# A change to a kernel

A Trainium2 kernel in Tile for eight cores. Each change is traced through the code before it is run; then its result is given, and at the end why.

## The inputs

From the reference program:

~~~python
D_MODEL = 1024
BATCH = 1
SEQ = 256
DEPTH = 2
D_FF = 2816
NORM_EPS = 1e-6
HY_WIDTH = D_MODEL // 4
HY_ORDER = 2
HY_SHORT = 3
HY_BANDS = 16
HY_EMB = 1 + 2 * HY_BANDS
HY_FILTER_HIDDEN = 64
HY_FAST_DECAY_PCT = 0.3
HY_SLOW_DECAY_PCT = 1.5
HY_DECAY_TARGET = 1e-2
HY_DECAY_SHIFT = 0.0
HY_IN = (HY_ORDER + 1) * HY_WIDTH
MLA_HEADS = 4
MLA_QK_NOPE = 128
MLA_QK_ROPE = 64
MLA_V_HEAD = 128
MLA_Q_LORA = D_MODEL // 4
MLA_KV_LORA = D_MODEL // 8
MLA_WIDTH = MLA_HEADS * MLA_V_HEAD
ROPE_BASE = 10000.0
Q_BLOCK = 128
GLA_HEADS = 4
GLA_WIDTH = D_MODEL // 4
GLA_KEY = GLA_WIDTH // 2
GLA_DK = GLA_KEY // GLA_HEADS
GLA_DV = GLA_WIDTH // GLA_HEADS
GLA_GATE_RANK = 16
GLA_GATE_NORM = 16.0
GLA_CHUNK = 64
MIX_WIDTH = HY_WIDTH + MLA_WIDTH + GLA_WIDTH
IN_SPLITS = (HY_IN, MLA_Q_LORA, MLA_KV_LORA, MLA_QK_ROPE, GLA_KEY, GLA_KEY, GLA_WIDTH, GLA_GATE_RANK, GLA_GATE_RANK, GLA_WIDTH)
IN_WIDTH = sum(IN_SPLITS)
kernel_name = 'hybrid_hyena_mla_gla_macaron_encoder'
~~~

The reference program's inputs, by name, type and shape, before any split over the cores:

~~~text
x: bfloat16 [1, 256, 1024]
ffn1_norm: bfloat16 [2, 1024]
ffn1_w_gate: bfloat16 [2, 1024, 2816]
ffn1_w_up: bfloat16 [2, 1024, 2816]
ffn1_w_down: bfloat16 [2, 2816, 1024]
mix_norm: bfloat16 [2, 1024]
w_in: bfloat16 [2, 1024, 2016]
hy_conv_w: bfloat16 [2, 3, 768]
hy_conv_b: bfloat16 [2, 768]
hy_filt_w1: bfloat16 [2, 33, 64]
hy_filt_b1: bfloat16 [2, 64]
hy_filt_freq1: bfloat16 [2, 64]
hy_filt_w2: bfloat16 [2, 64, 64]
hy_filt_b2: bfloat16 [2, 64]
hy_filt_freq2: bfloat16 [2, 64]
hy_filt_w3: bfloat16 [2, 64, 1024]
hy_skip: bfloat16 [2, 2, 256]
hy_out_norm: bfloat16 [2, 256]
mla_q_norm: bfloat16 [2, 256]
mla_w_uq: bfloat16 [2, 256, 768]
mla_kv_norm: bfloat16 [2, 128]
mla_w_ukv: bfloat16 [2, 128, 1024]
mla_out_norm: bfloat16 [2, 512]
gla_w_gate_fwd: bfloat16 [2, 16, 128]
gla_b_gate_fwd: bfloat16 [2, 128]
gla_w_gate_bwd: bfloat16 [2, 16, 128]
gla_b_gate_bwd: bfloat16 [2, 128]
gla_head_norm: bfloat16 [2, 64]
w_out: bfloat16 [2, 1024, 1024]
ffn2_norm: bfloat16 [2, 1024]
ffn2_w_gate: bfloat16 [2, 1024, 2816]
ffn2_w_up: bfloat16 [2, 1024, 2816]
ffn2_w_down: bfloat16 [2, 2816, 1024]
final_norm: bfloat16 [1024]
~~~

## The kernel

This version passes the check below. Parts that the changes do not touch are left out, as marked.

~~~python
import math
import numpy as np
import ml_dtypes
import concourse.bass as bass
from concourse import mybir
BF = mybir.dt.bfloat16
F32 = mybir.dt.float32
H16 = mybir.dt.float16
A = mybir.AluOpType
AF = mybir.ActivationFunctionType
AX = mybir.AxisListType
RG = [list(range(8))]
EPS = 1e-6
ALL8 = ("core_a", "core_b", "hbm")
LNEXP = "natural_log_exp_and_others"
SILU = "silu_and_others"
S = 256
TWO = {"XG", "ST", "xs", "xg", "g1", "s1", "u1", "sq", "st", "Rb", "h0", "h1", "h2"}
CH = ((0, 128), (128, 128), (256, 96))
def input_shard_spec():
    return {
        "ffn1_w_gate": (None, None, ALL8),
        "ffn1_w_up": (None, None, ALL8),
        "ffn1_w_down": (None, None, ALL8),
        "ffn2_w_gate": (None, None, ALL8),
        "ffn2_w_up": (None, None, ALL8),
        "ffn2_w_down": (None, None, ALL8),
        "w_out": (None, None, ALL8),
        "mla_w_uq": (None, None, ("core_a", "core_b")),
        "mla_w_ukv": (None, None, ("core_a", "core_b")),
    }
def _consts():
# ... lines 33 to 38 left out
    F = np.concatenate([fa, fb], 1)
    tile_rows = lambda m: m.reshape(-1, 128, m.shape[1]).transpose(1, 0, 2).reshape(128, -1)
    s = np.arange(256)
    TF = (s[:, None] <= s[None, :]) / 16.0
    TB = (s[:, None] >= s[None, :]) / 16.0
# ... lines 44 to 51 left out
        for H in range(2):
# ... lines 53 to 59 left out
    BIG = 30000.0
# ... lines 61 to 69 left out
    for T in range(2):
# ... lines 71 to 81 left out
        X = slice(128 * (1 - T), 128 * (1 - T) + 128)
# ... lines 83 to 96 left out
        rc = np.zeros((256, 2, 4))
# ... lines 98 to 100 left out
        rc = rc.reshape(2, 128, 2, 4).transpose(1, 0, 2, 3)
# ... lines 102 to 112 left out
    win = np.exp(-tt[:, None] * deltas[None, :])
# ... lines 114 to 127 left out
    def __init__(self, base, chain=()):
        self.base, self.chain = base, chain
    def __getitem__(self, k):
        return Ref(self.base, self.chain + (("i", (k,), {}),))
    def _call(self, name, a, k):
        return Ref(self.base, self.chain + ((name, a, k),))
    def rearrange(self, *a, **k):
        return self._call("rearrange", a, k)
    def unsqueeze(self, *a, **k):
        return self._call("unsqueeze", a, k)
    def to_broadcast(self, *a, **k):
        return self._call("to_broadcast", a, k)
    def region(self):
        if self.chain and self.chain[0][0] == "i":
            k = self.chain[0][1][0]
            return k if isinstance(k, tuple) else (k,)
        return ()
    def resolve(self):
        x = self.base.get()
        for name, a, k in self.chain:
            x = x[a[0]] if name == "i" else getattr(x, name)(*a, **k)
        return x
class Cell:
    def __init__(self, real=None, dt=None):
        self.real, self.dt, self.ops, self.writes = real, dt, [], []
        self.psum = dt is not None
    def get(self):
        return self.real
def _span(i):
    if isinstance(i, int):
        return i, i + 1
    if isinstance(i, slice) and i.step is None:
        if all(v is None or isinstance(v, int) for v in (i.start, i.stop)):
            return i.start or 0, 1 << 30 if i.stop is None else i.stop
    return 0, 1 << 30
def _overlap(a, b):
    for i, j in zip(a, b):
        (a0, a1), (b0, b1) = _span(i), _span(j)
        if a1 <= b0 or b1 <= a0:
            return False
    return True
class Node:
    def __init__(self, idx, eng):
        self.idx, self.eng, self.calls, self.deps, self.cells, self.hooks, self.done = idx, eng, [], set(), [], [], False
        self.names = []
class Recorder:
    def __init__(self, engines, new_bank):
        self.engines, self.new_bank = engines, new_bank
        self.nodes, self.brk, self.count = [], True, 0
    def engine(self, name):
        return RecEngine(self, name)
    def add(self, eng, method, args, kw):
        outs = [v for k, v in kw.items() if k == "accum_out"]
        ins = [v for k, v in kw.items() if k not in ("accum_out", "out") and isinstance(v, Ref)]
        outs.append(kw["out"] if "out" in kw else args[0])
        ins += [v for v in (args if "out" in kw else args[1:]) if isinstance(v, Ref)]
        n = self.nodes[-1] if self.nodes else None
        if not (eng == "PE" and not self.brk and n is not None and n.eng == "PE" and n.calls and n.calls[-1][4][-1].base is outs[-1].base):
            n = Node(len(self.nodes), eng)
            self.nodes.append(n)
        self.brk = False
        for r in ins:
            for m, w in r.base.writes:
                if m is not n and _overlap(r.region(), w.region()):
                    n.deps.add(m.idx)
        for r in outs:
            for m, w in r.base.writes:
                if m is not n and _overlap(r.region(), w.region()):
                    n.deps.add(m.idx)
            r.base.writes.append((n, r))
        for r in ins + outs:
            if n not in r.base.ops:
                r.base.ops.append(n)
                n.cells.append(r.base)
        n.calls.append((eng, method, args, kw, outs))
        return n
    def emit(self, order, pad):
        for i in order:
            n = self.nodes[i]
            assert all(self.nodes[d].done for d in n.deps), (i, n.deps)
            for c in n.cells:
                if c.psum and c.real is None:
                    self.new_bank(c)
            val = lambda v: v.resolve() if isinstance(v, Ref) else v
            for eng, method, args, kw, _ in n.calls:
                r = getattr(self.engines[eng], method)(*[val(v) for v in args], **{k: val(v) for k, v in kw.items()})
# ... lines 214 to 216 left out
            if i in pad:
                self.warm(pad[i], 256)
            n.done, n.seq = True, self.count
            self.count += 1
class RecEngine:
    def __init__(self, rec, name):
        self.rec, self.name = rec, name
    def __getattr__(self, method):
        return lambda *a, **k: self.rec.add(self.name, method, a, k)
ORDER = (
    (
# ... lines 228 to 245 left out
PAD = (
# ... lines 247 to 249 left out
LOG = []
def kernel(tc, ins, outs):
    nc = tc.nc
    V, AC, PE, PL = nc.vector, nc.scalar, nc.tensor, nc.gpsimd
    pid = nc.partition_id()
    T = pid & 1
# ... lines 256 to 260 left out
    FH = {}
    def ld(**kw):
        if FH.get("hold") is not None:
            FH["hold"].append(kw)
            return None
        issued.append(nc.sync.dma_start(**kw))
        return issued[-1]
# ... lines 268 to 274 left out
    ):
        banks = [None] * 7
        turn = [0]
        def bank_tile(b, dt):
            return pp.tile([128, 512 if dt == F32 else 1024], dt, name=f"ps{b}", tag=f"ps{b}", bufs=1)
        def ps(dt=F32):
            turn[0] = (turn[0] + 1) % 7
            return bank_tile(turn[0], dt)
        def at(shape, dt, name, **kw):
            kw.setdefault("bufs", 2 if name in TWO else 1)
            return ap.tile(shape, dt, name=name, tag=name, **kw)
        xt = wp.tile([128, 2, 1024], BF, name="xt")
        for t in range(2):
            (ld, ld2)[t](out=xt[:, t, :], in_=ins["x"][0, t * 128 : t * 128 + 128, :])
        xo = wp.tile([128, 2, 128], BF, name="xo")
        cb = wp.tile([128, 896], BF, name="cb")
        ld2(out=cb[:, 0:128], in_=cb_d[:, 0:128])
        ident = cb[:, 0:128]
        Fm = wp.tile([128, 2, 512], H16, name="Fm")
        Gb_ = wp.tile([128, 2, 256], H16, name="Gb")
        K4_ = wp.tile([128, 4, 2, 2, 2, 32], F32, name="K4")
        cs = wp.tile([24, 896], BF, name="cs")
        GS = cs[0:4, 0:128]
        SEL = cs[:, 128:640].rearrange("p (c m) -> p c m", c=4)
        def cum(d, H, c0, n):
            return cb[:, bass.ds(c0 + (256 + 384 * d - 128 * H), n)]
        g0 = wp.tile([128, 8], BF, name="g0")
        ld2(out=g0[:], in_=ins["ffn1_norm"][0].rearrange("(k p) -> p k", p=128))
        ld(out=xo[:], in_=ins["x"][0, :, bass.ds(pid * 128, 128)].rearrange("(t p) d -> p t d", p=128))
        def load_gu(nm, l, parts=(0, 1, 2, 3)):
            if (nm, l) not in FH:
                FH[nm, l] = [wp.tile([128, 8, 352], BF, name=f"{nm}{t}{l}", tag="w" + t, bufs=2) for t in "gu"]
            for i in parts:
                k = slice(4 * (i // 2), 4 * (i // 2) + 4)
                r = slice(512 * (i // 2), 512 * (i // 2) + 512)
                src = ins[nm + ("_w_gate", "_w_up")[i % 2]]
                ld(out=FH[nm, l][i % 2][:, k, :], in_=src[l, r, :].rearrange("(k p) c -> p k c", p=128))
            return FH[nm, l]
        def load_d(nm, l, parts=(0, 1, 2), wd=None):
            if wd is None:
                wd = wp.tile([128, 3072], BF, name=f"{nm}d{l}", tag="wd", bufs=2)
            src = ins[nm + "_w_down"][l].rearrange("(R f) c -> f R c", R=8)
            pair = ins[nm + "_w_down"][l].rearrange("(R f) c -> R f c", R=8)[:, 0:256, :].rearrange("R (p j) c -> p R (j c)", j=2)
            for c in parts:
                if c < 2:
                    dst = wd[:, 1024 * c : 1024 * c + 1024].rearrange("p (R f) -> p R f", R=4)
                    ld(out=dst, in_=pair[:, 4 * c : 4 * c + 4, :])
                else:
                    ld(out=wd[0:96, 2048:3072].rearrange("p (R c) -> p R c", R=8), in_=src[256:352])
            return wd
        def gu_cols(wt, k, c):
            return wt[:, k, c:256:2] if c < 2 else wt[:, k, 256:352]
        def d_rows(wd, c, r):
            return wd[:, 256 * r + 128 * c : 256 * r + 128 * c + 128] if c < 2 else wd[0:96, 2048 + 128 * r : 2176 + 128 * r]
        gu = {}
        dn = {}
        mixw = [dict(), dict()]
        own = bass.ds(pid * 128, 128)
        own32 = bass.ds(pid * 32, 32)
        def cols2(nm, name, sl=None, n=128, p0=0):
            v = wp.tile([128, 2], BF, name=name)
            src = ins[nm][:, sl] if sl is not None else ins[nm][:, :]
            ld(out=v[p0 : p0 + n, :], in_=src.rearrange("l p -> p l"))
            for l in range(2):
                mixw[l][name] = v[:, l : l + 1]
        def load_filt():
            w1 = wp.tile([33, 2, 64], BF, name="fw1")
            nc.gpsimd.dma_start(out=w1[:], in_=ins["hy_filt_w1"][:, :, :].rearrange("l a b -> a l b"))
            nc.gpsimd.dma_start(out=zt[:], in_=z_d[:, :])
            w2 = wp.tile([128, 64], BF, name="fw2")
            nc.gpsimd.dma_start(out=w2[:], in_=ins["hy_filt_w2"][:, :, :].rearrange("l a b -> (l a) b"))
            bfv = wp.tile([128, 4], BF, name="fb")
            for j, nm in enumerate(("hy_filt_b1", "hy_filt_freq1", "hy_filt_b2", "hy_filt_freq2")):
                nc.gpsimd.dma_start(out=bfv[:, j : j + 1], in_=ins[nm][:, :].rearrange("l a -> (l a)").unsqueeze(1))
            return w1, w2, bfv
        def load_small_a():
            cols2("mla_kv_norm", "kv_g")
            qg = wp.tile([128, 2, 2], BF, name="qg")
            ld(out=qg[:], in_=ins["mla_q_norm"][:, :].rearrange("l (k p) -> p l k", p=128))
            hsl = bass.ds(hd * 32, 32)
            ld(out=wz[0:16, :, 0:32], in_=ins["gla_w_gate_fwd"][:, :, hsl].rearrange("l a b -> a l b"))
            ld(out=wz[16:32, :, 32:64], in_=ins["gla_w_gate_bwd"][:, :, hsl].rearrange("l a b -> a l b"))
            ld(out=wz[32:33, :, 0:32], in_=ins["gla_b_gate_fwd"][:, hsl].unsqueeze(0))
            ld(out=wz[32:33, :, 32:64], in_=ins["gla_b_gate_bwd"][:, hsl].unsqueeze(0))
            for l in range(2):
                mixw[l].update(q_g=qg[:, l, :], wuq_raw=wuq[:, l], kv=wukv[:, l, :], wz=wz[:, l, :])
        def load_uq(l):
            ld(out=wuq[:, l], in_=ins["mla_w_uq"][l].rearrange("(k p) c -> p k c", p=128))
        def load_ukv(l):
            ld(out=wukv[:, l, :], in_=ins["mla_w_ukv"][l])
        def load_conv():
            cw = wp.tile([96, 2, 3], BF, name="cw")
            cbi = wp.tile([96, 2], BF, name="cbi")
            for j in range(3):
                sl = bass.ds(pid * 32 + j * 256, 32)
                for l in range(2):
                    nc.gpsimd.dma_start(out=cw[32 * j : 32 * j + 32, l, :], in_=ins["hy_conv_w"][l, :, sl].rearrange("a b -> b a"))
                nc.gpsimd.dma_start(out=cbi[32 * j : 32 * j + 32, :], in_=ins["hy_conv_b"][:, sl].rearrange("l b -> b l"))
            for l in range(2):
                mixw[l].update(cw=cw[:, l, :], cb=cbi[:, l : l + 1])
        def load_small_b():
            hg = wp.tile([64, 2], BF, name="hg")
            for j in range(2):
                ld(out=hg[32 * j : 32 * j + 32, :], in_=ins["hy_out_norm"][:, own32].rearrange("l p -> p l"))
            cols2("mla_out_norm", "mo_g", bass.ds(hd * 128, 128))
            cols2("ffn2_norm", "f2_g", own)
            nx = wp.tile([128, 2], BF, name="nx")
            ld(out=nx[:, 0:1], in_=ins["ffn1_norm"][1, own].unsqueeze(1))
            ld(out=nx[:, 1:2], in_=ins["final_norm"][own].unsqueeze(1))
            for l in range(2):
                mixw[l].update(hy_g=hg[:, l : l + 1], nx_g=nx[:, l : l + 1])
        def mix_cols(l):
            wi = ins["w_in"][l]
            cols = lambda c0, n: wi[:, c0 : c0 + n].rearrange("(k p) c -> p k c", p=128)
            dcols = lambda e, n: wi[:, bass.ds(e, n)].rearrange("(k p) c -> p k c", p=128)
            return cols, dcols
        def load_mix_a(l, parts=("H", "A0", "A1"), js=(0, 1, 2)):
            cols, dcols = mix_cols(l)
            if "H" in parts:
                wH = mixw[l]["wH"] if "wH" in mixw[l] else wp.tile([128, 8, 96], BF, name=f"wH{l}")
                for j in js:
                    ld(out=wH[:, :, 32 * j : 32 * j + 32], in_=dcols(pid * 32 + 256 * j, 32))
                mixw[l]["wH"] = wH
            wA = mixw[l]["wA"]
            if "A0" in parts:
                ld(out=wA[:, :, 0:32], in_=cols(1728, 32))
            if "A1" in parts:
                ld(out=wA[:, :, 64:128], in_=dcols(hd * 64 + 1760, 64))
        def load_mix_b(l, parts=(0, 1, 2, 3)):
            wi = ins["w_in"][l]
            wM = mixw[l]["wM"] if "wM" in mixw[l] else wp.tile([128, 8, 512], BF, name=f"wM{l}")
            for j in parts:
                ld(out=wM[:, 2 * j : 2 * j + 2, 0:448], in_=wi[256 * j : 256 * j + 256, 768:1216].rearrange("(k p) c -> p k c", p=128))
            mixw[l]["wM"] = wM
        def load_mix_c(l):
            cols, dcols = mix_cols(l)
            wQ = wp.tile([128, 8, 128], BF, name=f"wQ{l}")
            wK = wp.tile([128, 8, 128], BF, name=f"wK{l}")
            ld(out=wQ[:, :, 0:32], in_=dcols(hd * 32 + 1216, 32))
            ld(out=wK[:, :, 0:32], in_=dcols(hd * 32 + 1344, 32))
            wV = wp.tile([128, 8, 64], BF, name=f"wV{l}")
            mixw[l].update(wQ=wQ, wK=wK, wV=wV)
        def load_v1(wV):
            ld(out=wV[:], in_=mix_cols(1)[1](hd * 64 + 1472, 64))
        def load_wo(l):
            w = mixw[l]
            wo = ins["w_out"][l]
            woM = wp.tile([128, 4, 128], BF, name=f"woM{l}")
            ld(out=woM[:], in_=wo[256:768, :].rearrange("(h p) c -> p h c", p=128))
            woX = wp.tile([128, 8, 128], BF, name=f"woX{l}")
            for j in range(2):
                ld(out=woX[32 * j : 32 * j + 32, :, :], in_=wo[0:256, :].rearrange("(R p) c -> p R c", p=32))
            ld(out=woX[64:128, 0:4, :], in_=wo[768:1024, :].rearrange("(h p) c -> p h c", p=64))
            w.update(woM=woM, woX=woX)
        zt = wp.tile([33, 256], F32, name="zt")
        fw1, fw2, fbv = load_filt()
        load_conv()
        gu[0, 1] = load_gu("ffn1", 0)
        fw3 = wp.tile([128, 4, 32], BF, name="fw3")
        for l in range(2):
            ld(out=fw3[64 * l : 64 * l + 64], in_=ins["hy_filt_w3"][l].rearrange("h (j c) -> h j c", j=4)[:, :, own32])
        sk = wp.tile([1, 2, 2, 32], BF, name="sk")
        ld(out=sk[:], in_=ins["hy_skip"][:, :, own32].unsqueeze(0))
        wnd = wp.tile([128, 2, 32], F32, name="wnd")
        ld(out=wnd[:], in_=w_d[bass.ds(pid, 1)].rearrange("a p (h c) -> p (a h) c", h=2))
        cols2("mix_norm", "mix_g", own)
        dn[0, 1] = load_d("ffn1", 0)
        wz = wp.tile([33, 2, 64], BF, name="wz")
        PL.memset(wz[:], 0.0)
        wuq = wp.tile([128, 2, 2, 192], BF, name="wuq")
        wukv = wp.tile([128, 2, 256], BF, name="wukv")
        for l in range(2):
            wA = wp.tile([128, 8, 128], BF, name=f"wA{l}")
# ... lines 448 to 450 left out
        def load_second():
            load_mix_b(0, (0, 1))
        ctt = wp.tile([128, 528], BF, name="ctt")
        cnt = wp.tile([4, 768], BF, name="cnt")
        MK = ctt[:, 0:512]
        RC = ctt[:, 512:528].rearrange("p (h d g) -> p h d g", h=2, d=2)
        NQ = cnt[:, 0:256].rearrange("p (d t) -> p d t", d=2)
        NK = cnt[:, 256:768].rearrange("p (d t) -> p d t", d=2)
        cft = wp.tile([128, 516], H16, name="cft")
        COSQ, SINQ, CSK, GST = cft[:, 0:128], cft[:, 128:256], cft[:, 256:512], cft[:, 512:516]
        def load_late():
# ... lines 462 to 468 left out
            wQ = wp.tile([128, 8, 128], BF, name="wQ0")
            wK = wp.tile([128, 8, 128], BF, name="wK0")
# ... lines 471 to 476 left out
            wV = wp.tile([128, 8, 64], BF, name="wV0")
# ... lines 478 to 488 left out
        def later(gate, f, *a):
            n0 = len(issued)
            r = f(*a)
            dep = mybir.DependencyInfo(mybir.DependencyClass.Sync, mybir.DependencyReason.DATA)
            tc.add_manual_dep(issued[n0].ins, gate.ins.name, dep, reason="load window")
            return r
        g0f = wp.tile([128, 8], F32, name="g0f")
        V.tensor_copy(g0f[:], g0[:])
        zb = wp.tile([128, 512], BF, name="zb")
        V.memset(zb[:], 0.0)
        pwarm = pw.tile([128, 512], F32, name="pwarm")
        def warm(n, cols=512):
            mm = None
            for _ in range(n):
                mm = PE.matmul(pwarm[:, 0:cols], lhsT=zb[:, 0:128], rhs=zb[:, 0:cols], start=True, stop=True)
            return mm
        identh = wp.tile([128, 128], H16, name="identh")
        V.tensor_copy(identh[:], ident)
        ones = wp.tile([128, 4], BF, name="ones")
# ... lines 508 to 510 left out
        onesb = wp.tile([128, 3, 128], BF, name="onesb")
# ... lines 512 to 514 left out
        epst = wp.tile([128, 3], F32, name="epst")
        V.memset(epst[:, 0:1], EPS)
        V.memset(epst[:, 1:2], -0.5 * math.log(192.0))
        V.memset(epst[:, 2:3], EPS * EPS)
        st3 = wp.tile([128, 2, 3], BF, name="st3")
        V.memset(st3[:], 0.0)
# ... lines 521 to 523 left out
        TWO_PI = 2.0 * math.pi
        MAGIC = 12582912.0
        def sin_layer(pz, b, fr, name):
            a = at([128, S], F32, "fa")
            V.tensor_scalar(a[:], pz, b, fr, op0=A.add, op1=A.mult)
            n1 = at([128, S], F32, "fn")
            V.tensor_scalar(n1[:], a[:], 1.0 / TWO_PI, MAGIC, op0=A.mult, op1=A.add)
            n2 = at([128, S], F32, "fn2")
            V.tensor_scalar(n2[:], n1[:], MAGIC, None, op0=A.subtract)
            r = at([128, S], F32, "fn")
            V.scalar_tensor_tensor(r[:], n2[:], -TWO_PI, a[:], op0=A.mult, op1=A.add)
            r2 = at([128, S], F32, "fa")
            V.tensor_scalar(r2[:], r[:], 3.1415925, -3.1415925, op0=A.min, op1=A.max)
            return r2
        def sin_act(r2, name):
            o = at([128, S], F32, name)
            AC.activation(o[:], r2[:], AF.Sin)
            return o
        def filters_hidden1():
            FH["a1"] = sin_layer(FH["p1"][:, 0:S], fbv[:, 0:1], fbv[:, 1:2], "fh1")
        def filters_sin1():
            FH["h1"] = sin_act(FH["a1"], "fh1")
        def filters_p1():
            FH["p1"] = ps()
            PE.matmul(FH["p1"][:, 0:S], lhsT=FH["w1"][:], rhs=zt[:], start=True, stop=True)
        def filters_prep():
            w2 = at([128, 128], F32, "f2")
            V.memset(w2[:], 0.0)
            for l in range(2):
                V.tensor_copy(w2[64 * l : 64 * l + 64, 64 * l : 64 * l + 64], fw2[64 * l : 64 * l + 64, :])
            w3 = at([128, 128], F32, "f3")
            FH.update(w2=w2, w3=w3)
        def rsqrt(out, src, tmp, scale=1.0, bias=None):
            FH["ln"] = AC.activation(tmp, src, AF.Ln, scale=scale, bias=epst[0 : tmp.shape[0], 0:1] if bias is None else bias)
            AC.activation(out, tmp, AF.Exp, scale=-0.5)
        AC.preload_act_table_set(LNEXP)
        warm(7)
        ss4 = at([128, 2, 2], F32, "ss4")
        for half in range(2):
            for j in range(2):
                src, acc = xt[:, half, j * 512 : j * 512 + 512], ss4[:, half, j : j + 1]
                junk = ps()
                if j:
                    AC.activation(junk[:], src, AF.Square, accum_out=acc)
                else:
                    V.scalar_tensor_tensor(junk[:], src, 1.0, src, op0=A.mult, op1=A.mult, accum_out=acc)
        FH["w1"] = at([33, 128], F32, "f1")
        V.tensor_copy(FH["w1"][:], fw1[:].rearrange("p a b -> p (a b)"))
        ss0 = at([128, 2], F32, "ss0")
        V.reduce_sum(ss0[:], ss4[:], axis=AX.X)
        ln0 = at([128, 2], F32, "ln0")
        rs0 = at([128, 2], F32, "rs0")
        rsqrt(rs0[:], ss0[:], ln0[:], scale=1.0 / 1024)
        AC.preload_act_table_set(SILU)
        XG = at([128, 8, S], H16, "XG")
        xtn = ap.tile([128, 2, 1024], H16, name="xtn", tag="YG", bufs=1)
        for half in range(2):
            for kk in (0, 512):
                V.tensor_scalar(xtn[:, half, kk : kk + 512], xt[:, half, kk : kk + 512], rs0[:, half : half + 1], None, op0=A.mult)
        for half in range(2):
            hs = slice(half * 128, half * 128 + 128)
            for kk in range(0, 8, 4):
                p = ps(H16)
                for k in range(kk, kk + 4):
                    PE.transpose(p[:, (k - kk) * 128 : (k - kk) * 128 + 128], xtn[:, half, k * 128 : k * 128 + 128], identh[:])
                if kk == 0:
                    V.tensor_tensor(
                        XG[:, kk : kk + 4, hs],
                        p[:, 0:512].rearrange("p (k t) -> p k t", k=4),
                        g0[:, kk : kk + 4].unsqueeze(2).to_broadcast([128, 4, 128]),
                        op=A.mult,
                    )
                else:
                    if half:
                        V.tensor_tensor(
                            XG[:, 4:6, hs],
                            p[:, 0:256].rearrange("p (k t) -> p k t", k=2),
                            g0[:, 4:6].unsqueeze(2).to_broadcast([128, 2, 128]),
                            op=A.mult,
                        )
                    for k in range(kk + 2 * half, kk + 4):
                        AC.activation(XG[:, k, hs], p[:, (k - kk) * 128 : (k - kk) * 128 + 128], AF.Copy, scale=g0f[:, k : k + 1])
        xs = at([128, S], F32, "xs")
        p = ps(BF)
        for half in range(2):
            PE.transpose(p[:, half * 128 : half * 128 + 128], xo[:, half, :], ident)
        filters_p1()
        V.tensor_copy(xs[:], p[:, 0:256])
        filters_hidden1()
        filters_prep()
        def make_rb(pM, scale):
            tmp = at([128, S], F32, "lnM")
            Rb = at([128, S], F32, "Rb")
            rsqrt(Rb[:], pM[:, 0:S], tmp[:], scale=scale)
            return Rb
        def hilo_stat_mm(ST):
            pM = ps()
            PE.matmul(pM[:, 0:S], lhsT=onesb[0:8, 0, :], rhs=ST[:], start=True, stop=True)
            return pM
        def x_exchange(xg, xs, fill=None, nwarm=5, pre=0):
            XG = at([128, 8, S], BF, "XG")
            ST = at([8, S], BF, "ST")
            sq = at([128, S], BF, "sq")
            AC.activation(sq[:], xs[:], AF.Square)
            warm(pre)
            pst = ps()
            PE.matmul(pst[0:1, 0:S], lhsT=ones[:, 0:1], rhs=sq[:], start=True, stop=True)
            st = at([1, S], BF, "st")
            FH["st"] = V.tensor_copy(st[:], pst[0:1, 0:S])
            with tc.collective(replica_groups=RG, shared_outs=[XG[:], ST[:]], sems=2) as cc:
                s0, s1 = cc.sems
                cc.remote_dma_broadcast_einops(XG[:], xg[:], remote_sem=s0, repeat="R p f -> S p R f")
                cc.remote_dma_broadcast_einops(ST[:], st[:], remote_sem=s1, repeat="R p f -> S (R p) f")
                cc.wait_inc(s0, 16, acquire=[XG[:]])
                cc.wait_inc(s1, 16, acquire=[ST[:]])
            if fill is not None:
                fill()
            warm(nwarm)
            return XG, ST
        def ffn(XG, pM, mscale, wgu, wd, xs, gain, fills={}, win=None):
            wg, wu = wgu
            if pM is not None:
                Rb = make_rb(pM, mscale)
                AC.preload_act_table_set(SILU)
            HG = at([128, 3, 8, S], BF, "HG", bufs=1)
            hs = []
            for c, (c0, n) in enumerate(CH):
                pg, pu = ps(), ps()
                for k in range(8):
                    PE.matmul(pg[0:n, 0:S], lhsT=gu_cols(wg, k, c), rhs=XG[:, k, :], start=(k == 0), stop=(k == 7))
                for k in range(8):
                    PE.matmul(pu[0:n, 0:S], lhsT=gu_cols(wu, k, c), rhs=XG[:, k, :], start=(k == 0), stop=(k == 7))
                s1 = at([128, S], F32, "s1")
                h = at([128, S], BF, f"h{c}")
                if pM is None:
                    AC.activation(s1[0:n, :], pg[0:n, 0:S], AF.Silu)
                    FH["h"] = V.tensor_tensor(h[0:n, :], pu[0:n, 0:S], s1[0:n, :], op=A.mult)
                else:
                    g1 = at([128, S], F32, "g1")
                    V.tensor_tensor(g1[0:n, :], pg[0:n, 0:S], Rb[0:n, :], op=A.mult)
                    AC.activation(s1[0:n, :], g1[0:n, :], AF.Silu)
                    u1 = at([128, S], F32, "u1")
                    V.tensor_tensor(u1[0:n, :], s1[0:n, :], Rb[0:n, :], op=A.mult)
                    V.tensor_tensor(h[0:n, :], pu[0:n, 0:S], u1[0:n, :], op=A.mult)
                hs.append(h)
                if c in fills:
                    fills[c]()
            if pM is not None:
                AC.preload_act_table_set(LNEXP)
            pd = ps()
            with tc.collective(replica_groups=RG, shared_outs=[HG[:, 0], HG[:, 1], HG[0:96, 2]], sems=3) as cc:
                for c, (c0, n) in enumerate(CH):
                    cc.remote_dma_broadcast_einops(HG[0:n, c], hs[c][0:n, :], remote_sem=cc.sems[c], repeat="R p f -> S p R f")
                for c, (c0, n) in enumerate(CH):
                    cc.wait_inc(cc.sems[c], 16, acquire=[HG[0:n, c]])
            xgp = at([128, S], F32, "xgp")
            mm = V.tensor_scalar(xgp[:], xs[:], gain[:, 0:1], None, op0=A.mult)
            if "g" in fills:
                later(mm, fills["g"])
            hg = at([128, 1], F32, "hgain")
            V.tensor_scalar(hg[:], gain[:, 0:1], 0.5, None, op0=A.mult)
            for c, (c0, n) in enumerate(CH):
                if c and pM is not None:
                    warm(2 if c == 1 else 1)
                for r in range(8):
                    mm = PE.matmul(
                        pd[:, 0:S], lhsT=d_rows(wd, c, r), rhs=HG[0:n, c, r, :], start=(c == 0 and r == 0), stop=(c == 2 and r == 7)
                    )
                    if c == 1 and r == 0 and win is not None:
                        later(mm, win)
            xg = at([128, S], BF, "xg")
            V.scalar_tensor_tensor(xg[:], pd[:, 0:S], hg[:, 0:1], xgp[:], op0=A.mult, op1=A.add)
            xn = at([128, S], F32, "xs")
            mm = V.scalar_tensor_tensor(xn[:], pd[:, 0:S], 0.5, xs[:], op0=A.mult, op1=A.add)
            if "x" in fills:
                later(mm, fills["x"])
            return xn, xg
        def filters_hidden2():
            p2 = ps()
            PE.matmul(p2[:, 0:S], lhsT=FH["w2"][:], rhs=FH["h1"][:], start=True, stop=True)
            FH["h2"] = sin_act(sin_layer(p2[:, 0:S], fbv[:, 2:3], fbv[:, 3:4], "fh2"), "fh2")
        outer_at, outer_ps = at, ps
        def mixers(l, XG, ST, xs, gain):
# ... lines 707 to 711 left out
            def new_bank(dt):
                age = lambda b: (-1, (b - turn0) % 7) if owner[b] is None else (max(n.seq for n in owner[b].ops), 0)
                free = [b for b in range(7) if owner[b] is None or all(n.done for n in owner[b].ops)]
                turn[0] = min(free, key=age)
                return bank_tile(turn[0], dt)
            rec = Recorder({"DVE": nc.vector, "ACT": nc.scalar, "PE": nc.tensor, "POOL": nc.gpsimd}, None)
            def new_cell_bank(cell):
                cell.real = new_bank(cell.dt)
                owner[turn[0]] = cell
            rec.new_bank, rec.warm = new_cell_bank, warm
            V, AC, PE, PL = rec.engine("DVE"), rec.engine("ACT"), rec.engine("PE"), rec.engine("POOL")
            CP = PL if l == 0 else V
            live_at, live_ps = outer_at, outer_ps
            def at_(shape, dt, name, **kw):
                return Ref(Cell(real=live_at(shape, dt, name, **kw)))
            def ps(dt=F32):
                return Ref(Cell(dt=dt))
            def filters_taps():
                h2, w3 = FH["h2"], FH["w3"]
                h = at_([128, 2, 2, 4, 32], F32, "hflt")
                for l in range(2):
                    p3 = ps()
                    rows = slice(64 * l, 64 * l + 64)
                    for H in range(2):
                        PE.matmul(p3[:, H * 128 : H * 128 + 128], lhsT=h2[rows, H * 128 : H * 128 + 128], rhs=w3[rows, :], start=True, stop=True)
                    for H in range(2):
                        V.tensor_tensor(
# ... lines 739 to 744 left out
                V.memset(hv[0:1, 0, :, 1, :], 0.0)
                V.tensor_tensor(hv[0:1, 0, :, 0, :], hv[0:1, 0, :, 0, :], sk[:].rearrange("p l o c -> p (l o) c"), op=A.add)
                hsum = at_([128, 2, 4, 32], H16, "hsum")
                hdif = at_([128, 2, 4, 32], H16, "hdif")
                for H in range(2):
                    V.tensor_tensor(hsum[:, H], hv[:, H, :, 0, :], hv[:, H, :, 1, :], op=A.add)
                    V.tensor_tensor(hdif[:, H], hv[:, H, :, 0, :], hv[:, H, :, 1, :], op=A.subtract)
                return hsum, hdif
            def filters_spectra(hsum, hdif, Gb, K4):
# ... lines 754 to 757 left out
                for i in range(4):
                    src = hsum if i < 2 else hdif
                    for H in range(2):
                        PE.matmul(
                            pk[:, i * 128 : i * 128 + 128],
                            lhsT=Fm[:, H, i * 128 : i * 128 + 128],
                            rhs=src[:, H].rearrange("p a b -> p (a b)"),
                            start=(H == 0),
                            stop=(H == 1),
# ... lines 767 to 788 left out
            def prep_mix(l):
                cwf = Ref(Cell(real=wp.tile([96, 2], F32, name=f"cwf{l}")))
                V.tensor_copy(cwf[:, 0:1], w["cw"][:, 1:2])
                V.tensor_copy(cwf[:, 1:2], w["cb"][:, 0:1])
                w["cwf"] = cwf
                qa = Ref(Cell(real=wp.tile([128, 2, 2, 128], BF, name=f"qa{l}")))
                raw = w["wuq_raw"]
                for j in range(2):
                    CP.tensor_copy(qa[:, :, 0, 64 * j : 64 * j + 64], raw[:, :, 128:192])
                    CP.tensor_copy(qa[:, :, 1, 64 * j : 64 * j + 32], raw[:, :, 160:192])
                    CP.tensor_copy(qa[:, :, 1, 64 * j + 32 : 64 * j + 64], raw[:, :, 128:160])
                w["qa"] = qa
# ... lines 801 to 808 left out
            def proj(lhs, n, rhs=None, N=S):
                p = ps()
                for k in range(8):
                    PE.matmul(p[0:n, 0:N], lhsT=lhs(k), rhs=XG[:, k, :] if rhs is None else rhs(k), start=(k == 0), stop=(k == 7))
                return p
            def abs_exp_ln(src, n, p0, nm):
                a = at_([128, n], F32, nm + "a")
                AC.activation(a[p0:128, :], src, AF.Abs)
                e = at_([128, n], F32, nm + "e")
                AC.activation(e[p0:128, :], a[p0:128, :], AF.Exp, scale=-1.0)
                ll = at_([128, n], F32, nm + "l")
                AC.activation(ll[p0:128, :], e[p0:128, :], AF.Ln, bias=1.0)
                return ll
            def dft(rhs):
                pU = ps()
                for i in range(4):
                    for H in range(2):
                        PE.matmul(
                            pU[:, i * 32 : i * 32 + 32], lhsT=Fm[:, H, i * 128 : i * 128 + 128], rhs=rhs(H), start=(H == 0), stop=(H == 1)
                        )
                return pU
            def spectrum(pU, o):
                pr = at_([128, 2, 128], F32, f"pr{o}")
                V.tensor_tensor(
                    pr[:],
                    pU[:, 0:128].unsqueeze(1).to_broadcast([128, 2, 128]),
                    K4[:, 2 * l + o].rearrange("p r a f c -> p r (a f c)"),
                    op=A.mult,
                )
                Y = at_([128, 2, 64], BF, f"Yf{o}")
                V.tensor_tensor(Y[:], pr[:, :, 0:64], pr[:, :, 64:128], op=A.add)
                return Y[:].rearrange("p r (f c) -> p (r f) c", f=2)
            def idft(Yv):
                py = ps()
                for H in range(2):
                    for i in range(4):
                        PE.matmul(
                            py[:, H * 32 : H * 32 + 32], lhsT=Fm[:, i, H * 128 : H * 128 + 128] if i < 2 else Gb[:, i - 2, H * 128 : H * 128 + 128], rhs=Yv[:, i, :], start=(i == 0), stop=(i == 3)
                        )
                return py[:, 0:64].rearrange("p (h c) -> p h c", h=2)
            wM = Ref(Cell(real=w["wM"]))
            (AC.copy if l == 0 else V.tensor_copy)(wM[:, :, 448:480], wM[:, :, 416:448])
            (AC.copy if l == 0 else V.tensor_copy)(wM[:, :, 480:512], wM[:, :, 384:416])
            pH = proj(lambda k: w["wH"][:, k, :], 96)
            pM = ps()
            PE.matmul(pM[:, 0:S], lhsT=onesb[0:8, 0, :], rhs=ST[:], start=True, stop=True)
            pMc = ps()
            for H in range(2):
                PE.matmul(pMc[:, H : H + 1], lhsT=ST[:, H * 128 : H * 128 + 128], rhs=ones[0:8, 1:2], start=True, stop=True)
            lnM = at_([128, S], F32, "lnM")
            Rb = at_([128, S], F32, "Rb")
            AC.activation(lnM[:], pM[:, 0:S], AF.Ln, bias=epst[:, 0:1])
            AC.activation(Rb[:], lnM[:], AF.Exp, scale=-0.5)
            pA = proj(lambda k: w["wA"][:, k, :], 128)
            Mc = at_([128, 2], F32, "Mc")
            V.tensor_scalar(Mc[:], pMc[:, 0:2], EPS, None, op0=A.add)
            lnc = at_([128, 2], F32, "lnc")
            AC.activation(lnc[:], Mc[:], AF.Ln)
            rc = at_([128, 2], F32, "rc")
            rbi = AC.activation(rc[:], lnc[:], AF.Exp, scale=-0.5)
            def start_loads(gate):
                if l == 0:
                    gu[0, 2] = load_gu("ffn2", 0)
                    gu[1, 1] = load_gu("ffn1", 1, (0,))
                else:
                    later(gate, load_v1, w["wV"])
                    load_wo(1)
                    gu[1, 2] = load_gu("ffn2", 1)
                    dn[1, 2] = load_d("ffn2", 1)
            rbi.hooks.append(start_loads)
            up = at_([96, S + 2], F32, "up")
# ... lines 880 to 882 left out
            PL.memset(gg[32:33, :], 1.0)
            V.tensor_tensor(up[:, 1 : S + 1], pH[0:96, 0:S], Rb[0:96, :], op=A.mult)
            V.tensor_tensor(gg[0:32, :], pA[0:32, 0:S], Rb[0:32, :], op=A.mult)
            c0 = at_([96, S], F32, "c0")
            AC.activation(c0[:], up[:, 1 : S + 1], AF.Identity, scale=w["cwf"][:, 0:1], bias=w["cwf"][:, 1:2])
            c1 = at_([96, S], F32, "c1")
            V.scalar_tensor_tensor(c1[:], up[:, 0:S], w["cw"][:, 0:1], c0[:], op0=A.mult, op1=A.add)
            c2 = at_([96, S], BF, "c2")
            V.scalar_tensor_tensor(c2[:], up[:, 2 : S + 2], w["cw"][:, 2:3], c1[:], op0=A.mult, op1=A.add)
            rr = at_([128, 128], F32, "rr")
            V.tensor_tensor(rr[64:128, :], pA[64:128, ownq], Rb[64:128, ownq], op=A.mult)
            pkv = proj(lambda k: wM[:, k, 256:384], 128)
            EM = at_([128, S], F32, "EM")
            AC.activation(EM[:], pM[:, 0:S], AF.Identity, scale=EPS, bias=epst[:, 2:3])
            sqk = at_([128, S], BF, "sqk")
            AC.activation(sqk[:], pkv[:, 0:S], AF.Square)
            pz = ps()
            for H in range(2):
                PE.matmul(pz[:, H * 64 : H * 64 + 64], lhsT=gg[:, H * 128 : H * 128 + 128], rhs=w["wz"][:], start=True, stop=True)
            zl = abs_exp_ln(pz[:, 0:128], 128, 0, "z")
            pcq = ps()
            for m in range(2):
                for k in range(8):
                    PE.matmul(
                        pcq[:, m * 128 : m * 128 + 128], lhsT=wM[:, k, m * 128 : m * 128 + 128], rhs=XG[:, k, ownq], start=(k == 0), stop=(k == 7)
                    )
            pQ, pkr, pvg = ps(), ps(), ps()
            CSR = at_([128, S], F32, "CSR")
            PL.tensor_tensor(CSR[:], CSK, Rb[:], op=A.mult)
            pu = ps(BF)
            u = at_([128, 2, 96], BF, "u")
# ... lines 914 to 916 left out
            pss = ps()
            PE.matmul(pss[:, 0:S], lhsT=onesb[:, 1, :], rhs=sqk[:], start=True, stop=True)
            tk = at_([128, S], F32, "tk")
            V.tensor_tensor(tk[:], pss[:, 0:S], EM[:], op=A.add)
            for k in range(8):
                PE.matmul(pQ[:, 0:128], lhsT=w["wQ"][:, k, :], rhs=XG[:, k, ownq], start=(k == 0), stop=(k == 7))
            pU = dft(lambda H: u[:, H, 0:32])
            gl = at_([128, 128], BF, "gl")
            V.scalar_tensor_tensor(gl[:], pz[:, 0:128], 0.0, zl[:], op0=A.min, op1=A.subtract)
# ... lines 926 to 951 left out
            for d in range(2):
                pE = ps()
                PE.matmul(pE[:, 0:128], lhsT=GS, rhs=NQ[:, d, :], start=True, stop=False)
                for H in range(2):
                    PE.matmul(pE[:, 0:128], lhsT=g4[:, H, d].rearrange("p a b -> p (a b)"), rhs=cum(d, H, T * 128, 128), start=False, stop=(H == 1))
                rec.brk = True
                PE.matmul(pE[:, 128:384], lhsT=GS, rhs=NK[:, d, :], start=True, stop=False)
                for H in range(2):
                    PE.matmul(pE[:, 128:384], lhsT=g4[:, H, d].rearrange("p a b -> p (a b)"), rhs=cum(d, H, 0, 256), start=False, stop=(H == 1))
# ... lines 961 to 980 left out
            q4 = at_([128, 128], F32, "q4")
            V.scalar_tensor_tensor(q4[:], pQ[:, 0:128], 32.0**-0.5, Rb[:, ownq], op0=A.mult, op1=A.mult)
            pk, pv = ps(), ps()
            PE.matmul(pk[:, 0:S], lhsT=w["kv"][:, 0:128], rhs=ckn[:], start=True, stop=True)
            for H in range(2):
                PE.matmul(
                    pv[:, H * 128 : 128 + H * 128], lhsT=ckn[:, H * 128 : H * 128 + 128], rhs=w["kv"][:, 128:256], start=True, stop=True
                )
            qn = at_([128, 128], H16, "qn")
            AC.copy(qn[:], pq[:, 0:128])
            kn = at_([128, S], H16, "kn")
            AC.copy(kn[:], pk[:, 0:S])
            pU = dft(lambda H: zh[:, H, :])
            eq = at_([128, 2, 128], F32, "eq")
            ek = at_([128, 2, S], F32, "ek")
# ... lines 996 to 999 left out
            for k in range(8):
                PE.matmul(pkr[:, 0:S], lhsT=wM[:, k, 384:512], rhs=XG[:, k, :], start=(k == 0), stop=(k == 7))
            vm = at_([128, S], H16, "vm")
            V.tensor_copy(vm[:], pv[:, 0:256])
# ... lines 1004 to 1007 left out
            qr = at_([128, 128], H16, "qr")
            V.tensor_tensor(qr[:], qr1[:], qr2[:], op=A.add)
            tq = at_([128, 1], F32, "tq")
            V.scalar_tensor_tensor(tq[:], Mc[:, bass.ds(T, 1)], EPS, pq[:, 384:385], op0=A.mult, op1=A.add)
            lq = at_([128, 1], F32, "lq")
            AC.activation(lq[:], tq[:], AF.Ln)
# ... lines 1014 to 1020 left out
            cv2 = idft(Yv)
            pK = proj(lambda k: w["wK"][:, k, :], 128)
            psc = ps()
            PE.matmul(psc[:, 0:S], lhsT=qn[:], rhs=kn[:], start=True, stop=False)
            PE.matmul(psc[:, 0:S], lhsT=qr[:], rhs=krt[:], start=False, stop=True)
            yh = at_([128, 2, 32], BF, "yh")
            V.tensor_tensor(yh[:], cv2, u[:, :, 64:96], op=A.mult)
            for H in range(2):
                for k in range(8):
                    PE.matmul(
                        pvg[:, H * 64 : 64 + H * 64],
                        lhsT=XG[:, k, H * 128 : H * 128 + 128],
                        rhs=w["wV"][:, k, :],
                        start=(k == 0),
                        stop=(k == 7),
                    )
            k4 = at_([128, S], F32, "k4")
            V.tensor_tensor(k4[:], pK[:, 0:S], Rb[:], op=A.mult)
            mx = at_([128, 1], F32, "mx")
            V.reduce_max(mx[:], psc[:, 0:S], axis=AX.X)
# ... lines 1041 to 1056 left out
            for d in range(2):
                for H in range(2):
                    PE.matmul(
                        pa[:, (d * 2 + H) * 128 : (d * 2 + H) * 128 + 128], lhsT=kE[:, d, H * 128 : H * 128 + 128], rhs=qE[:, d, :], start=True, stop=True
                    )
            yt = at_([128, S], BF, "yt")
# ... lines 1063 to 1065 left out
            for H in range(2):
                AC.activation(vg[:, H, :], pvg[:, H * 64 : 64 + H * 64], AF.Copy, scale=rc[:, H : H + 1])
            V.tensor_scalar(yt[0:64, 128:256], pty[0:64, 0:128], w["hy_g"][:, 0:1], None, op0=A.mult)
            ri = at_([128, 1], F32, "rinv")
# ... lines 1070 to 1089 left out
            psg = ps()
            PE.matmul(psg[64:128, 0:128], lhsT=onesb[64:128, 2, 0:64], rhs=sqg[64:128, :], start=True, stop=True)
            pst = ps()
            PE.matmul(pst[0:3, 0:128], lhsT=st3[0:64, 0, :], rhs=sqh[:], start=True, stop=False)
            PE.matmul(pst[0:3, 0:128], lhsT=st3[:, 1, :], rhs=sqo[:], start=False, stop=True)
            y1 = at_([128, 128], F32, "y1")
            V.tensor_tensor(y1[64:128, :], pog[64:128, 0:128], rg[64:128, :], op=A.mult)
# ... lines 1097 to 1105 left out
            LOG.append(rec)
            V, AC, PE, PL, at, ps = nc.vector, nc.scalar, nc.tensor, nc.gpsimd, live_at, live_ps
            yt, sty, w = yt.base.real, sty.base.real, mixw[l]
            YG = at([128, 8, S], BF, "YG", bufs=1)
            YS = at([24, 128], BF, "YS", bufs=1)
# ... lines 1111 to 1117 left out
            xl = at([128, S], BF, "xl")
            V.tensor_copy(xh[:], xs[:])
            V.tensor_tensor(xl[:], xs[:], xh[:], op=A.subtract)
            gate = warm(4)
            if l == 0:
                dn[0, 2] = later(gate, load_d, "ffn2", 0)
                load_gu("ffn1", 1, (1,))
            pg_, pm_, ph2, psel = ps(), ps(), (ps(), ps()), ps()
            for t in (xh, xl):
                PE.matmul(pg_[:, 0:S], lhsT=ident, rhs=t[:], start=(t is xh), stop=False)
            for c in range(4):
                PE.matmul(psel[:, c * 128 : c * 128 + 128], lhsT=SEL[:, c, :], rhs=YS[:], start=True, stop=True)
            warm(3)
            lsel = at([128, 512], F32, "lsel")
            RS = at([128, 512], F32, "RS")
            AC.activation(lsel[:], psel[:], AF.Ln, bias=epst[:, 0:1])
            AC.activation(RS[:], lsel[:], AF.Exp, scale=-0.5)
            for H in range(2):
                for r in range(8):
                    PE.matmul(
                        ph2[H][:, 0:128],
                        lhsT=w["woX"][32 * H : 32 * H + 32, r, :],
                        rhs=YG[32 * H : 32 * H + 32, r, 128:256],
                        start=(r == 0),
                        stop=(r == 7),
                    )
            for h in range(4):
                PE.matmul(pm_[:, 0:S], lhsT=w["woM"][:, h, :], rhs=YG[:, 2 * h : 2 * h + 2, 0:128], start=(h == 0), stop=(h == 3))
            for h in range(4):
                PE.matmul(pg_[:, 0:S], lhsT=w["woX"][64:128, h, :], rhs=YG[64:128, 2 * h : 2 * h + 2, 128:256], start=False, stop=(h == 3))
            warm(5)
            t1 = at([128, S], F32, "t1")
            for H in range(2):
                hs_ = slice(H * 128, H * 128 + 128)
                V.tensor_tensor(t1[:, hs_], ph2[H][:, 0:128], RS[:, hs_], op=A.mult)
            t2 = at([128, S], F32, "t2")
            V.tensor_tensor(t2[:], pm_[:, 0:S], RS[:, S : 2 * S], op=A.mult)
            V.tensor_tensor(t2[:], t2[:], t1[:], op=A.add)
            xn = at([128, S], F32, "xs")
            V.tensor_tensor(xn[:], pg_[:, 0:S], t2[:], op=A.add)
            xg = at([128, S], BF, "xg")
            V.tensor_scalar(xg[:], xn[:], gain[:, 0:1], None, op0=A.mult)
            return xn, xg
        def d11_first():
            load_gu("ffn1", 1, (2, 3))
            dn[1, 1] = load_d("ffn1", 1, ())
        for l in range(2):
            w = mixw[l]
            if l == 0:
                fills = {0: filters_sin1, 1: lambda: AC.copy(FH["w3"][:], fw3[:].rearrange("p a b -> p (a b)")), 2: lambda: (filters_hidden2(), later(FH["h"], load_second)), "g": lambda: load_mix_b(0, (2, 3)), "x": lambda: load_mix_a(0, ('H',), (0,))}
                xs, xg = ffn(XG, None, 1.0, gu[0, 1], dn[0, 1], xs, w["mix_g"], fills)
            else:
                XG, ST = x_exchange(xg, xs, lambda: (later(FH["st"], load_d, "ffn1", 1, (0, 1, 2), dn[1, 1]), load_mix_b(1, (0, 1))), pre=4)
                xs, xg = ffn(XG, hilo_stat_mm(ST), 1.0, gu[1, 1], dn[1, 1], xs, w["mix_g"], win=lambda: load_mix_b(1, (2, 3)))
            XG, ST = x_exchange(xg, xs, (lambda: (AC.preload_act_table_set(LNEXP), later(FH["st"], load_late))) if l == 0 else None, 0 if l == 0 else 5, pre=4)
            xs, xg = mixers(l, XG, ST, xs, w["f2_g"])
            XG, ST = x_exchange(xg, xs, (lambda: (later(FH["st"], load_mix_a, 1), load_mix_c(1), load_uq(1), load_ukv(1))) if l == 0 else None)
            xs, xg = ffn(XG, hilo_stat_mm(ST), 1.0, gu[l, 2], dn[l, 2], xs, w["nx_g"], win=d11_first if l == 0 else None)
        pf = ps(BF)
        for H in range(2):
            PE.transpose(pf[:, H * 128 : H * 128 + 128], xg[:, H * 128 : H * 128 + 128], ident)
        fx = at([128, 2, 128], BF, "fx")
        V.tensor_copy(fx[:].rearrange("p a b -> p (a b)"), pf[:, 0:S])
        sq = at([128, S], BF, "sq")
        AC.activation(sq[:], xs[:], AF.Square)
        pst = ps()
        PE.matmul(pst[0:1, 0:S], lhsT=ones[:, 0:1], rhs=sq[:], start=True, stop=True)
        st = at([1, S], BF, "st")
        V.tensor_copy(st[:], pst[0:1, 0:S])
        FX = wp.tile([128, 2, 8, 128], BF, name="FX")
        ST = at([8, S], BF, "ST")
        with tc.collective(replica_groups=RG, shared_outs=[FX[:], ST[:]], sems=2) as cc:
            s0, s1 = cc.sems
            cc.remote_dma_broadcast_einops(FX[:], fx[:], remote_sem=s0, repeat="R p t f -> S p t R f")
            cc.remote_dma_broadcast_einops(ST[:], st[:], remote_sem=s1, repeat="R p f -> S (R p) f")
            cc.wait_inc(s0, 16, acquire=[FX[:]])
            cc.wait_inc(s1, 16, acquire=[ST[:]])
        pc = ps()
        for H in range(2):
            PE.matmul(pc[:, H : H + 1], lhsT=ST[:, H * 128 : H * 128 + 128], rhs=ones[0:8, 1:2], start=True, stop=True)
        lnc = at([128, 2], F32, "lnc")
        AC.activation(lnc[:], pc[:, 0:2], AF.Ln, bias=epst[:, 0:1])
        rc = at([128, 2], F32, "rc")
        AC.activation(rc[:], lnc[:], AF.Exp, scale=-0.5)
        of = wp.tile([128, 2, 1024], BF, name="of")
        for H in range(2):
            V.tensor_scalar(of[:, H, :], FX[:, H].rearrange("p r f -> p (r f)"), rc[:, H : H + 1], None, op0=A.mult)
            ld(out=outs[0][0, H * 128 : H * 128 + 128, :], in_=of[:, H, :])
~~~

## The check

Each version is built for the chip and then run in the instruction-level simulator with its race detector on. The run must end, and the outputs must be finite and agree with the reference within bounds. A version can fail by a data race, a semaphore race, a deadlock, NaN or inf, wrong values, a read of memory that it has not written, or a refusal by the build. The simulator fills memory that was never written with NaN and refuses most reads of bytes that still belong to an earlier tile. Tile gives a tile its slot at its first write; tiles of one tag take their slots in the order in which the code first writes them, while other ready work may be reordered; a deadlock over slots is found when the kernel is built.

## Change 1, to the kernel above

~~~diff
--- before.py
+++ after.py
@@ -616,6 +616,10 @@
             Rb = at([128, S], F32, "Rb")
             rsqrt(Rb[:], pM[:, 0:S], tmp[:], scale=scale)
             return Rb
+        def pow_rb(pM):
+            Rb = at([128, S], F32, "Rb")
+            nc.gpsimd.tensor_scalar(Rb[:], pM[:, 0:S], EPS, -0.5, op0=A.add, op1=A.pow)
+            return Rb
         def hilo_stat_mm(ST):
             pM = ps()
             PE.matmul(pM[:, 0:S], lhsT=onesb[0:8, 0, :], rhs=ST[:], start=True, stop=True)
@@ -643,8 +647,9 @@
         def ffn(XG, pM, mscale, wgu, wd, xs, gain, fills={}, win=None):
             wg, wu = wgu
             if pM is not None:
-                Rb = make_rb(pM, mscale)
                 AC.preload_act_table_set(SILU)
+                if True:
+                    Rb = pow_rb(hilo_stat_mm(pM))
             HG = at([128, 3, 8, S], BF, "HG", bufs=1)
             hs = []
             for c, (c0, n) in enumerate(CH):
@@ -1168,11 +1173,11 @@
                 xs, xg = ffn(XG, None, 1.0, gu[0, 1], dn[0, 1], xs, w["mix_g"], fills)
             else:
                 XG, ST = x_exchange(xg, xs, lambda: (later(FH["st"], load_d, "ffn1", 1, (0, 1, 2), dn[1, 1]), load_mix_b(1, (0, 1))), pre=4)
-                xs, xg = ffn(XG, hilo_stat_mm(ST), 1.0, gu[1, 1], dn[1, 1], xs, w["mix_g"], win=lambda: load_mix_b(1, (2, 3)))
+                xs, xg = ffn(XG, ST, 1.0, gu[1, 1], dn[1, 1], xs, w["mix_g"], win=lambda: load_mix_b(1, (2, 3)))
             XG, ST = x_exchange(xg, xs, (lambda: (AC.preload_act_table_set(LNEXP), later(FH["st"], load_late))) if l == 0 else None, 0 if l == 0 else 5, pre=4)
             xs, xg = mixers(l, XG, ST, xs, w["f2_g"])
             XG, ST = x_exchange(xg, xs, (lambda: (later(FH["st"], load_mix_a, 1), load_mix_c(1), load_uq(1), load_ukv(1))) if l == 0 else None)
-            xs, xg = ffn(XG, hilo_stat_mm(ST), 1.0, gu[l, 2], dn[l, 2], xs, w["nx_g"], win=d11_first if l == 0 else None)
+            xs, xg = ffn(XG, ST, 1.0, gu[l, 2], dn[l, 2], xs, w["nx_g"], win=d11_first if l == 0 else None)
         pf = ps(BF)
         for H in range(2):
             PE.transpose(pf[:, H * 128 : H * 128 + 128], xg[:, H * 128 : H * 128 + 128], ident)
~~~

### Trace

1. The diff, hunk by hunk.
 - Hunk 1 adds `pow_rb(pM)`: a tile of tag "Rb" (F32, [128, 256], two slots because "Rb" is in `TWO`), written by `nc.gpsimd.tensor_scalar` from `pM[:, 0:S]` with add EPS, then pow -0.5.
 - Hunk 2, in `ffn`: `make_rb(pM, mscale)` goes, the SILU preload comes first, then `Rb = pow_rb(hilo_stat_mm(pM))`.
 - Hunk 3 makes the three `ffn` calls with statistics (layer 1 ffn1, both ffn2) pass `ST` in place of `hilo_stat_mm(ST)`.

2. Names and shapes of the moved call. The parameter `pM` of `ffn` now holds `ST`, the [8, 256] BF tile returned by `x_exchange`. `hilo_stat_mm(pM)` runs `PE.matmul(pM[:, 0:S], lhsT=onesb[0:8, 0, :], rhs=ST[:], start=True, stop=True)` with its own local `pM = ps()`. The contraction is 8 partitions, the output 128 by 256 fp32, 1 KiB in one 2 KiB bank. `ST` is written by the broadcast and acquired by `cc.wait_inc(s1, 16, acquire=[ST[:]])`. The first call passes `None`, so `if pM is not None` skips it. Nothing is undefined here.

3. Bank turns. Formerly `hilo_stat_mm(ST)` was evaluated as an argument, just before `ffn` was entered; now it is evaluated inside `ffn` before the first `pg, pu = ps(), ps()`. No `ps()` call lies between those points, because the SILU preload takes no bank. `turn[0]` therefore advances in the same sequence and every later bank is unchanged.

4. The statistic's scaling. `make_rb` had Ln with `scale=1.0` and bias `epst[:, 0:1]` = EPS, then Exp with scale -0.5, that is (m + EPS)^-0.5. `pow_rb` computes (m + EPS) pow -0.5, the same function. `mscale` is 1.0 at all three calls. Arithmetic would agree, so wrong values do not arise from the formula.

5. Operand legality of the new instruction. Which memory does each operand lie in? `Rb` comes from `at`, which allocates in `ap`; the engines write `Rb` as an ordinary tile and `TWO` gives it two slots. The input is what `hilo_stat_mm` returns: the local `pM = ps()`. `ps` returns `bank_tile(turn[0], dt)`, which is `pp.tile([128, 512 if dt == F32 else 1024], dt, name=f"ps{b}", tag=f"ps{b}", bufs=1)`. That tile is the destination of `PE.matmul`, and TensorE can write only PSUM, so the source of the new instruction is PSUM.

6. The engine that reads it is `nc.gpsimd`, named explicitly; it is not `nc.any`, so no routing to another engine takes place. The Trainium skill, "PSUM — Partial Sum Buffer", states that GpSimd can neither read nor write PSUM, and that an operation on it with a PSUM operand fails the compiler back end's BIR verifier. Could a copy into SBUF stand between the matmul and the read? `pow_rb` has only the tile creation and the `tensor_scalar`; `pM[:, 0:S]` is passed directly. The other printed GpSimd uses stay on SBUF: `PL.memset(wz[:], 0.0)`, `PL.tensor_tensor(CSR[:], CSK, Rb[:], op=A.mult)` with `CSK` from `cft`, and `CP.tensor_copy(qa..., raw...)` with `wuq`. So this instruction is illegal, on three calls, each reached unconditionally: layer 0 ffn2, layer 1 ffn1, layer 1 ffn2. `if True:` gates nothing.

7. Slots of "Rb" and "lnM". `pow_rb` allocates one "Rb" per call as `make_rb` did, so the rotation over two slots is unchanged. "lnM" is no longer taken in `ffn`; `mixers` still allocates its own and writes it with `AC.activation(lnM[:], pM[:, 0:S], AF.Ln, ...)` before reading it. No unwritten read comes from this.

8. Activation tables. With Ln and Exp gone from the start of `ffn`, SILU loaded first suits `AF.Silu`; `AC.preload_act_table_set(LNEXP)` still follows the chunk loop before the mixers. `FH["ln"]`, which `rsqrt` sets, has no printed reader; `make_rb` stays defined but uncalled. That place closes on those lines.

9. Ordering. The new read of `pM` and write of `Rb` go through tiles, so Tile would supply the semaphores from matmul to reader and from reader to `V.tensor_tensor(g1[0:n, :], pg[0:n, 0:S], Rb[0:n, :], op=A.mult)`. No race or cyclic wait is visible.

10. Weighing. One fault was found: a GpSimd instruction whose source is a PSUM bank. It is independent of schedule and data, and belongs to the rules checked on building, so it would be met before any simulated value. The remaining doubt is whether this build enforces that rule on the instruction. The forecast is a refusal by the build.

Verdict before the run: the build refuses it (chance of passing: 4 in 100).

### Result

The version was refused by the build.

~~~text
AssertionError: tensor_scalar on nc.gpsimd: op0=add and op1=pow must each be one of bypass, add, subtract, mult, max, min, is_equal, is_gt, is_ge, is_le, is_lt, the Pool engine's TENSOR_SCALAR op set (neuron-cc: NCC_IXCG966 "Instruction engine check failed (Pool)"; a bit-vector op pair is a Vector-engine-only form there, NCC_IBIR766). not_equal and the bit-vector ops run on nc.vector.tensor_scalar; divide, pow, mod and abs_max on neither engine's tensor_scalar
~~~

## Trying a fix

The message says that `tensor_scalar` on `nc.gpsimd` has no `pow`, and that `nc.vector` has none either. The line of `pow_rb` with `op0=A.add, op1=A.pow` sets it off; all three `ffn` calls with statistics reach it. Steps 5 and 6 name another fault of that line, its PSUM source, which the operation check met first. Moving the line to VectorE therefore cures only the second fault. A repair has to form (m + EPS)^-0.5 from permitted operations, read PSUM on VectorE or ScalarE and leave ScalarE on SILU, as the change intends. Heron's iteration s = 0.5*s + 0.5*(m + EPS)/s does this with VectorE reciprocals, and converges from any positive start. Restoring Ln and Exp would undo the purpose. No other printed line uses `pow`.

~~~diff
--- before.py
+++ after.py
@@ -619,5 +619,14 @@
         def pow_rb(pM):
             Rb = at([128, S], F32, "Rb")
-            nc.gpsimd.tensor_scalar(Rb[:], pM[:, 0:S], EPS, -0.5, op0=A.add, op1=A.pow)
+            mh = at([128, S], F32, "lnM")
+            V.tensor_scalar(mh[:], pM[:, 0:S], EPS, 0.5, op0=A.add, op1=A.mult)
+            s = at([128, S], F32, "u1")
+            V.tensor_scalar(s[:], mh[:], 0.5, None, op0=A.add)
+            q = at([128, S], F32, "g1")
+            for _ in range(7):
+                V.reciprocal(q[:], s[:])
+                V.tensor_tensor(q[:], q[:], mh[:], op=A.mult)
+                V.scalar_tensor_tensor(s[:], s[:], 0.5, q[:], op0=A.mult, op1=A.add)
+            V.reciprocal(Rb[:], s[:])
             return Rb
         def hilo_stat_mm(ST):
~~~

All new operations are VectorE adds, multiplies and reciprocals, and only the first reads PSUM. The start is 0.5*(m + EPS) + 0.5; seven rounds settle for m between about 0.001 and 1000. Tags `lnM`, `u1` and `g1` already exist at this size, so no slot space is added, and each tile's uses end inside `pow_rb`. `h` still waits for `ST` through `Rb`. The risks are a mean square outside that range and the schedule shift; both look small. Chance of passing: 87 in 100.

The patched version passed the check.

The build accepts the patched version, and it passes the simulator's check on the inputs run, so neither the range nor the schedule made it fail there; it was not run on a chip. It removes `pow` and the PSUM read by GpSimd together, so neither is tested alone. "which the operation check met first" says more than the message shows: no PSUM check appears in it. GpSimd's share of the work is given up, and the SILU-first order and the moved statistic stay. `make_rb` remains uncalled.

## Why change 1 failed

The rule that decides the case comes from the message: each operation of a `tensor_scalar` must be one that its engine supports. The PSUM rule that the trace found is a second one, and the run does not show whether this build enforces it on the instruction. Before the change both were met: `make_rb` formed the inverse square root on ScalarE, which may read PSUM, with `AF.Ln` and `AF.Exp`.

On a chip. The build refuses this version, so no program exists and nothing reaches a chip.

The trace in hindsight. Step 6 chose the right instruction and the refusal, but rested on its PSUM source, while the message rejects the operation. The PSUM objection stands on the skill page, yet neither result tests it alone.

Step 4 compares the two formulas correctly, but "`pow_rb` computes (m + EPS) pow -0.5" takes for granted that the instruction exists. Step 10 falls short in "One fault was found": the instruction holds two, the operation and the memory. Step 6's list of the other printed GpSimd uses is incomplete: it leaves out `PL.memset(gg[32:33, :], 1.0)` and the `nc.gpsimd.dma_start` calls, which does not affect the result.

The patched version has neither fault: VectorE reads the bank once, and the rest works on SBUF tiles. Recounted, the three calls, the bank order and the two "Rb" slots agree with the code. Step 7's account of "lnM" holds for the failing version; the patched version takes that tag in `ffn` again. Step 10's doubt about enforcement stays open for PSUM.

To carry over. When a change moves arithmetic to another engine's `tensor_scalar`, check both `op0` and `op1` against that engine's allowed operations, as well as the memory of each operand; agreement of the formula does not show that the instruction exists.
